# A change to a kernel

A Trainium2 kernel in Tile for eight cores. Each change is traced through the code before it is run; then its result is given, and at the end why.

## The inputs

From the reference program:

~~~python
D_MODEL = 1024
BATCH = 1
SEQ = 2048
DEPTH = 1
HEAD_DIM = 64
N_Q_HEADS = 16
N_KV_HEADS = 4
GROUP = N_Q_HEADS // N_KV_HEADS
ATTN_WIDTH = N_Q_HEADS * HEAD_DIM
KV_WIDTH = N_KV_HEADS * HEAD_DIM
WINDOW = 128
BLOCK = 128
ROT_DIM = HEAD_DIM // 4
ROPE_THETA = 500000.0
NEG_INF = -1e30
LRU_WIDTH = 1024
LRU_BLOCKS = 16
LRU_BLOCK_W = LRU_WIDTH // LRU_BLOCKS
CONV_W = 4
LRU_C = 8.0
MIX_WIDTH = ATTN_WIDTH + LRU_WIDTH
IN_DIM = ATTN_WIDTH + 2 * KV_WIDTH + ATTN_WIDTH + 2 * LRU_WIDTH
SPLITS = tuple(np.cumsum([ATTN_WIDTH, KV_WIDTH, KV_WIDTH, ATTN_WIDTH, LRU_WIDTH]).tolist())
EPS = 1e-6
kernel_name = "hymba_swa_sink_rglru_hybrid"
_drawn_inputs = setup_float32
def setup_float32(seed: int = 0) -> dict:
    key = jax.random.key(0)
    ks = jax.random.split(key, 16)
    f32 = jnp.float32
    x = jax.random.normal(ks[0], (BATCH, SEQ, D_MODEL), f32)
    ln_gain = 1.0 + 0.02 * jax.random.normal(ks[1], (DEPTH, D_MODEL), f32)
    w_in = jax.random.normal(ks[2], (DEPTH, D_MODEL, IN_DIM), f32) * D_MODEL ** -0.5
    sinks = 0.5 * jax.random.normal(ks[3], (DEPTH, N_Q_HEADS), f32)
    conv_w = jax.random.normal(ks[4], (DEPTH, CONV_W, LRU_WIDTH), f32) * CONV_W ** -0.5
    conv_b = 0.02 * jax.random.normal(ks[5], (DEPTH, LRU_WIDTH), f32)
    w_rgate = jax.random.normal(ks[6], (DEPTH, LRU_BLOCKS, LRU_BLOCK_W, LRU_BLOCK_W), f32) * LRU_BLOCK_W ** -0.5
    b_rgate = 0.02 * jax.random.normal(ks[7], (DEPTH, LRU_WIDTH), f32)
    w_igate = jax.random.normal(ks[8], (DEPTH, LRU_BLOCKS, LRU_BLOCK_W, LRU_BLOCK_W), f32) * LRU_BLOCK_W ** -0.5
    b_igate = 0.02 * jax.random.normal(ks[9], (DEPTH, LRU_WIDTH), f32)
    a0 = jax.random.uniform(ks[10], (DEPTH, LRU_WIDTH), f32, 0.9, 0.999)
    sig = a0 ** (1.0 / LRU_C)
    lru_lambda = jnp.log(sig) - jnp.log1p(-sig)
    attn_out_gain = 1.0 + 0.02 * jax.random.normal(ks[11], (DEPTH, ATTN_WIDTH), f32)
    lru_out_gain = 1.0 + 0.02 * jax.random.normal(ks[12], (DEPTH, LRU_WIDTH), f32)
    w_out = jax.random.normal(ks[13], (DEPTH, MIX_WIDTH, D_MODEL), f32) * MIX_WIDTH ** -0.5
    final_gain = 1.0 + 0.02 * jax.random.normal(ks[14], (D_MODEL,), f32)
    return {"x": x, "ln_gain": ln_gain, "w_in": w_in, "sinks": sinks,
            "conv_w": conv_w, "conv_b": conv_b, "w_rgate": w_rgate, "b_rgate": b_rgate,
            "w_igate": w_igate, "b_igate": b_igate, "lru_lambda": lru_lambda,
            "attn_out_gain": attn_out_gain, "lru_out_gain": lru_out_gain,
            "w_out": w_out, "final_gain": final_gain}
def setup_float32(seed=0):
    import zlib
    import numpy as np
    out = dict(_drawn_inputs(seed))
    spreads = {}
    factors = {'sinks': 8.0,
     'b_rgate': 8.0,
     'b_igate': 8.0,
     'attn_out_gain': 5.649,
     'lru_out_gain': 5.897,
     'final_gain': 2.871}
    for name, (base, spread) in spreads.items():
        noise = np.random.default_rng([zlib.crc32(name.encode()), seed]).standard_normal(out[name].shape)
        drawn = base * np.exp(spread * noise) if base else spread * noise
        out[name] = __import__('jax').numpy.asarray(drawn.astype(out[name].dtype))
    for name, factor in factors.items():
        out[name] = (out[name] * factor).astype(out[name].dtype)
    return out
def setup_inputs():
    return {k: jnp.asarray(v).astype(jnp.bfloat16) for k, v in setup_float32(0).items()}
~~~

## The kernel

This version passes the check below.

~~~python
from contextlib import ExitStack
import numpy as np
import ml_dtypes
import concourse.bass as bass
import concourse.tile as tile
from concourse.libnrt import PhysicalAddress, get_dma_mask_from_physical, logical_to_physical_core_id
from concourse import mybir
from concourse.masks import make_identity
BF = mybir.dt.bfloat16
F32 = mybir.dt.float32
U16 = mybir.dt.uint16
U32 = mybir.dt.uint32
ACT = mybir.ActivationFunctionType
ALU = mybir.AluOpType
AX = mybir.AxisListType
PSUM = bass.MemoryType.PSUM
NC8 = 8
D = 1024
S = 2048
T = S // NC8
HALO = 128
W = T + HALO
KC = D // 128
QO, KO, VO, GO, XO, LO = 0, 1024, 1280, 1536, 2560, 3584
EPS = 1e-6
NEG = -1e30
BF_NP = ml_dtypes.bfloat16
def input_shard_spec():
    return {}
def _tables():
    pos = np.arange(S, dtype=np.float64)
    inv = 500000.0 ** (-np.arange(0, 16, 2, dtype=np.float64) / 16)
    ang = pos[None, :] * inv[:, None]
    c, s = np.cos(ang), np.sin(ang)
    C = np.ones((64, HALO + S))
    Sn = np.zeros((64, HALO + S))
    C[0:8, HALO:] = c
    C[8:16, HALO:] = c
    Sn[0:8, HALO:] = -s
    Sn[8:16, HALO:] = s
    C = np.concatenate([C, C], 0)
    Sn = np.concatenate([Sn, Sn], 0)
    P = np.zeros((128, 128))
    for b in (0, 64):
        for d in range(8):
            P[b + 8 + d, b + d] = 1.0
            P[b + d, b + 8 + d] = 1.0
    F = np.zeros((NC8, 128, 18), np.float32)
    for p in range(NC8):
        for r in range(NC8):
            F[p, :, r] = 1.0 if r < p else 0.0
            F[p, :, 8 + r] = 0.0 if (r < p) else 1.0
        F[p, :, 8] = 0.0
        F[p, :, 16] = 0.0 if p == 0 else 1.0
        F[p, :, 17] = NEG if p == 0 else 0.0
    return C.astype(BF_NP), Sn.astype(BF_NP), P.astype(BF_NP), F
def kernel(tc, ins, outs):
    nc = tc.nc
    out = outs[0]
    Cn, Sn, Pn, Fn = _tables()
    tC = nc.inline_tensor(Cn, name="tab_cos")
    tS = nc.inline_tensor(Sn, name="tab_sin")
    tP = nc.inline_tensor(Pn, name="tab_perm")
    tF = nc.inline_tensor(Fn, name="tab_flags")
    V, A, G, PE = nc.vector, nc.scalar, nc.gpsimd, nc.tensor
    win = ins["w_in"][0].rearrange("(k p) n -> p k n", p=128)
    wout = ins["w_out"][0].rearrange("(k p) n -> p k n", p=128)
    x = ins["x"][0]
    groups = [list(range(NC8))]
    with (
        tc.tile_pool(name="const", bufs=1) as cp,
        tc.tile_pool(name="work", bufs=1) as wp,
        tc.tile_pool(name="rot", bufs=2) as rp,
        tc.tile_pool(name="pmm", bufs=3, space=PSUM) as pmm,
        tc.tile_pool(name="ptp", bufs=1, space=PSUM) as ptp,
        ExitStack() as stk,
        tc.manual_schedule(engines={mybir.EngineType.PE, mybir.EngineType.Activation, mybir.EngineType.DVE,
                                    mybir.EngineType.Pool, mybir.EngineType.SP}),
    ):
        pxp = stk.enter_context(tc.tile_pool(name="pxp", bufs=4, space=PSUM))
        grow = cp.tile([8, 128], BF, name="grow")
        nc.sync.dma_start(out=grow[:], in_=ins["ln_gain"][0].rearrange("(c p) -> c p", p=128))
        pid = nc.sync.partition_id()
        xs = [cp.tile([128, D], BF, name=f"xs{t}") for t in range(3)]
        pida = nc.scalar.partition_id()
        nc.scalar.dma_start(out=xs[1][:], in_=x[bass.ds(pida * T, 128), :])
        nc.sync.dma_start(out=xs[2][:], in_=x[bass.ds(pid * T + 128, 128), :])
        nc.sync.dma_start(out=xs[0][:], in_=x[bass.ds((pid * T + (S - HALO)) % S, 128), :])
        NV = 64
        vrow = cp.tile([NV, 128], BF, name="vrow")
        off = {}
        o = 0
        rows = {}
        vrow2 = cp.tile([16, 128], BF, name="vrow2")
        for n, c in [("conv_b", 8), ("b_rgate", 8), ("b_igate", 8), ("lru_lambda", 8)]:
            off[n] = o
            o += c
        off["conv_w"] = o
        def row(eng, n):
            eng.dma_start(out=vrow[off[n]:off[n] + 8, :], in_=ins[n][0].rearrange("(c p) -> c p", p=128))
        warm = cp.tile([128, 512], BF, name="warm")
        V.memset(warm[:], 0.0)
        dummy = cp.tile([128, 2], F32, name="dummy")
        V.memset(dummy[:], 0.0)
        A.activation(dummy[:, 0:1], dummy[:, 1:2], ACT.Softplus)
        row(nc.scalar, "b_rgate")
        nc.scalar.dma_start(out=vrow[o:o + 32, :], in_=ins["conv_w"][0].rearrange("t (c p) -> (t c) p", p=128))
        flags = cp.tile([128, 18], F32, name="flags")
        nc.sync.dma_start(out=flags[:], in_=tF[bass.ds(pid, 1), :, :].rearrange("a p n -> (a p) n"))
        wx = cp.tile([128, KC, D], BF, name="wx")
        wlr = cp.tile([128, KC, D], BF, name="wlr")
        for t, c0, i in [(wx, XO, 0), (wx, XO, 1), (wlr, LO, 0), (wx, XO, 2), (wlr, LO, 1), (wx, XO, 3), (wlr, LO, 2), (wlr, LO, 3)]:
            nc.sync.dma_start(out=t[:, :, i * 256:(i + 1) * 256], in_=win[:, :, c0 + i * 256:c0 + (i + 1) * 256])
        wl = {}
        def load_w(name, c0, cols):
            t = cp.tile([128, KC, cols], BF, name="w_" + name)
            nc.sync.dma_start(out=t[:], in_=win[:, :, c0:c0 + cols])
            wl[name] = t
        cosT = cp.tile([128, W], BF, name="cosT")
        sinT = cp.tile([128, W], BF, name="sinT")
        nc.sync.dma_start(out=cosT[:], in_=tC[:, bass.ds(pid * T, W)])
        nc.sync.dma_start(out=sinT[:], in_=tS[:, bass.ds(pid * T, W)])
        load_w("kv", KO, 512)
        load_w("q0", QO, 512)
        for i in range(2):
            load_w(f"g{i}", GO + i * 512, 512)
        load_w("q1", QO + 512, 512)
        wo = cp.tile([128, 16, D], BF, name="wo")
        for i in range(4):
            j = (i + 2) % 4
            nc.sync.dma_start(out=wo[:, 4 * j:4 * j + 4, :], in_=wout[:, 4 * j:4 * j + 4, :])
        ident = cp.tile([128, 128], BF, name="ident")
        make_identity(nc, ident[:])
        wrb = cp.tile([128, KC, 128], BF, name="wrb")
        wib = cp.tile([128, KC, 128], BF, name="wib")
        V.memset(wrb[:], 0.0)
        V.memset(wib[:], 0.0)
        mtmp = cp.tile([128, 128], F32, name="mtmp")
        V.memset(mtmp[:], 1.0)
        mcur = cp.tile([128, 128], BF, name="mcur")
        V.memset(mcur[:], 1.0)
        mhalf = cp.tile([128, 4], F32, name="mhalf")
        V.memset(mhalf[:], -0.5)
        ones = cp.tile([128, 1], BF, name="ones")
        V.memset(ones[:], 1.0)
        row(nc.gpsimd, "lru_lambda")
        row(nc.gpsimd, "b_igate")
        row(nc.gpsimd, "conv_b")
        for t, n in ((wrb, "w_rgate"), (wib, "w_igate")):
            src = ins[n][0].rearrange("(c two) i d -> two i c d", two=2)
            nc.gpsimd.dma_start(out=t[0:64, :, 0:64], in_=src[0])
            nc.gpsimd.dma_start(out=t[64:128, :, 64:128], in_=src[1])
        pw = pxp.tile([128, 512], F32, name="x")
        def warmup(n):
            for i in range(n):
                PE.matmul(pw[:], warm[:, 128:256], warm[:], start=True, stop=True)
        warmup(6)
        def expand(dst, srcvec, n):
            V.tensor_copy(dst[:], srcvec.unsqueeze(2).to_broadcast([128, 8, n]))
        pv = ptp.tile([128, 8], BF, name="tp")
        PE.transpose(pv[:], grow[:], ident[0:8, 0:8])
        warmup(7)
        gln = cp.tile([128, KC, 128], BF, name="gln")
        expand(gln, pv[:], 128)
        hT = cp.tile([128, KC, W], BF, name="hT")
        ss = cp.tile([128, 3], F32, name="ss")
        rr = cp.tile([128, 3], F32, name="rr")
        phs = {}
        def n_sq(t, on_dve=False):
            junk = wp.tile([128, D], BF, name="a" if on_dve else "junk")
            if on_dve:
                V.scalar_tensor_tensor(junk[:], xs[t][:], 1.0, xs[t][:], ALU.mult, ALU.mult, accum_out=ss[:, t:t + 1])
            else:
                A.activation(junk[:], xs[t][:], ACT.Square, accum_out=ss[:, t:t + 1])
        def n_r(t):
            G.tensor_scalar(ss[:, t:t + 1], ss[:, t:t + 1], 1.0 / D, EPS, ALU.mult, ALU.add)
            G.tensor_tensor(rr[:, t:t + 1], ss[:, t:t + 1], mhalf[:, 0:1], ALU.pow)
            if t == 0:
                G.tensor_tensor(rr[:, 0:1], rr[:, 0:1], flags[:, 16:17], ALU.mult)
        def n_h(t):
            h = wp.tile([128, D], BF, name=("sq", "iu", "w2")[t])
            V.tensor_scalar(h[:], xs[t][:], rr[:, t:t + 1], None, ALU.mult)
            ph = pmm.tile([128, KC, 128], BF, name="mm")
            for k in range(KC):
                PE.transpose(ph[:, k, :], h[:, k * 128:(k + 1) * 128], ident[:])
            warmup(1)
            phs[t] = ph
        def n_e(t):
            V.tensor_tensor(hT[:, :, t * 128:(t + 1) * 128], phs[t][:], gln[:], ALU.mult)
        n_sq(1)
        n_sq(2)
        n_sq(0, True)
        n_r(1)
        n_r(2)
        n_r(0)
        n_h(1)
        n_h(2)
        n_e(1)
        n_h(0)
        n_e(2)
        n_e(0)
        nc.gpsimd.dma_start(out=vrow2[0:8, :], in_=ins["lru_out_gain"][0].rearrange("(c p) -> c p", p=128))
        nc.gpsimd.dma_start(out=vrow2[8:16, :], in_=ins["attn_out_gain"][0].rearrange("(c p) -> c p", p=128))
        perm = cp.tile([128, 128], BF, name="perm")
        nc.gpsimd.dma_start(out=perm[:], in_=tP[:, :])
        sinkb = cp.tile([128, 16], BF, name="sinkb")
        nc.gpsimd.dma_start(out=sinkb[:], in_=ins["sinks"][0].partition_broadcast(128))
        fgb = cp.tile([128, D], BF, name="fgb")
        nc.gpsimd.dma_start(out=fgb[:], in_=ins["final_gain"][:].partition_broadcast(128))
        selm = cp.tile([128, 128], U32, name="selm")
        G.affine_select(out=mtmp[:], in_=mtmp[:], compare_op=ALU.is_gt, fill=0.0, base=0,
                        pattern=[[1, 128]], channel_multiplier=-1)
        G.affine_select(out=mcur[:], in_=mcur[:], compare_op=ALU.is_ge, fill=0.0, base=0,
                        pattern=[[1, 128]], channel_multiplier=-1)
        pv = ptp.tile([128, NV], BF, name="tp")
        PE.transpose(pv[:], vrow[:], ident[0:NV, 0:NV])
        vec = cp.tile([128, NV], F32, name="vec")
        A.copy(vec[:], pv[:])
        def vc(name, i):
            return vec[:, off[name] + i: off[name] + i + 1]
        hbr = cp.tile([128, 16], F32, name="hbr")
        sp = cp.tile([128, 8], F32, name="sp")
        A.activation(sp[:], vec[:, off["lru_lambda"]:off["lru_lambda"] + 8], ACT.Softplus, scale=-1.0)
        chn = cp.tile([128, 8], F32, name="chn")
        chp = cp.tile([128, 8], F32, name="chp")
        G.tensor_scalar(hbr[:], vec[:, off["b_rgate"]:off["b_rgate"] + 16], 0.5, None, ALU.mult)
        G.tensor_scalar(chn[:], sp[:], -4.0, None, ALU.mult)
        G.tensor_scalar(chp[:], sp[:], 4.0, None, ALU.mult)
        u = wp.tile([128, KC, T], BF, name="u")
        a = wp.tile([128, KC, T], F32, name="a")
        w2 = wp.tile([128, KC, T], F32, name="w2")
        iu = wp.tile([128, KC, T], BF, name="iu")
        sr = wp.tile([128, KC], F32, name="sr")
        sgl = wp.tile([128, KC, T], BF, name="sgl")
        xp, cv, trs, ys, ats, gls, tis = {}, {}, {}, {}, {}, {}, {}
        def x_part(c, lo, hi):
            for k in range(KC):
                PE.matmul(xp[c][:, lo:hi], wx[:, k, c * 128:c * 128 + 128], hT[:, k, HALO - 3 + lo:HALO - 3 + hi],
                          start=k == 0, stop=k == KC - 1)
        def x_ident(c):
            cv[c] = rp.tile([128, T], F32, name="cv")
            A.activation(cv[c][:], xp[c][:, 0:T], ACT.Identity, bias=vc("conv_b", c), scale=vc("conv_w", c))
        def x_tap(c, tap):
            dst = u[:, c, :] if tap == 3 else cv[c][:]
            V.scalar_tensor_tensor(dst, xp[c][:, tap:tap + T], vc("conv_w", tap * 8 + c), cv[c][:], ALU.mult, ALU.add)
        def gates(c):
            pg = pmm.tile([128, 2, T], F32, name="mm")
            PE.matmul(pg[:, 0, :], wrb[:, c, :], u[:, c, :], start=True, stop=True)
            PE.matmul(pg[:, 1, :], wib[:, c, :], u[:, c, :], start=True, stop=True)
            tr = trs[c] = rp.tile([128, T], F32, name="tr")
            A.activation(tr[:], pg[:, 0, :], ACT.Tanh, bias=hbr[:, c:c + 1], scale=0.5, accum_out=sr[:, c:c + 1])
            ti = rp.tile([128, T], BF, name="ti")
            A.activation(ti[:], pg[:, 1, :], ACT.Tanh, bias=hbr[:, 8 + c:9 + c], scale=0.5)
            if c >= 6:
                tis[c] = ti
            else:
                G.tensor_tensor(iu[:, c, :], ti[:], u[:, c, :], ALU.mult)
                G.tensor_tensor(iu[:, c, :], iu[:, c, :], u[:, c, :], ALU.add)
        def log_a(c):
            if c % 2 == 0:
                ys[c // 2] = rp.tile([128, 2, T], F32, name="y")
            V.tensor_scalar(ys[c // 2][:, c % 2, :], trs[c][:], 1.0, chn[:, c:c + 1], ALU.add, ALU.mult)
        def decay(P):
            y = ys[P]
            c2 = slice(2 * P, 2 * P + 2)
            A.activation(a[:, c2, :], y[:], ACT.Exp)
            th = rp.tile([128, 2, T], F32, name="th")
            A.activation(th[:], y[:], ACT.Tanh, scale=-1.0)
            a2 = rp.tile([128, 2, T], F32, name="a2")
            (V if P == 3 else G).tensor_tensor(a2[:], a[:, c2, :], a[:, c2, :], ALU.mult)
            ats[P] = (a2, th)
        def one_m(P):
            a2, th = ats[P]
            V.scalar_tensor_tensor(w2[:, 2 * P:2 * P + 2, :], a2[:], 1.0, th[:], ALU.add, ALU.mult)
        def g_lru(c):
            if c % 2 == 0:
                gls[c // 2] = pmm.tile([128, 2, T], F32, name="mm")
            for k in range(KC):
                PE.matmul(gls[c // 2][:, c % 2, :], wlr[:, k, c * 128:c * 128 + 128], hT[:, k, HALO:W],
                          start=k == 0, stop=k == KC - 1)
            if c % 2:
                A.copy(sgl[:, c - 1:c + 1, :], gls[c // 2][:])
        carry = wp.tile([128, 2, KC], F32, name="carry")
        tot = wp.tile([128, KC], F32, name="tot")
        for c in range(KC + 2):
            if 0 <= c - 2 < KC:
                log_a(c - 2)
                if c - 2 in tis:
                    V.scalar_tensor_tensor(iu[:, c - 2, :], tis[c - 2][:], 1.0, u[:, c - 2, :], ALU.add, ALU.mult)
            if c >= 4 and c % 2 == 0:
                one_m((c - 4) // 2)
            if c < KC:
                if c == 0:
                    for j in (0, 1):
                        xp[j] = pxp.tile([128, 512], F32, name="x")
                        x_part(j, 3, 131)
                    for j in (0, 1):
                        x_part(j, 131, 259)
                    for j in (0, 1):
                        x_part(j, 0, 3)
                elif c > 1:
                    xp[c] = pxp.tile([128, 512], F32, name="x")
                    x_part(c, 0, T + 3)
                x_ident(c)
                for tap in (1, 2, 3):
                    x_tap(c, tap)
            if c == KC + 1:
                V.scalar_tensor_tensor(tot[:], sr[:], float(T), chn[:], ALU.add, ALU.mult)
            if c >= 3 and c % 2:
                decay((c - 3) // 2)
            if 1 <= c <= KC:
                g_lru(c - 1)
                gates(c - 1)
        A.activation(carry[:, 0, :], tot[:], ACT.Exp)
        qT = cp.tile([128, 8, T], BF, name="w_qT")
        qs = {}
        def q_mm(c2):
            pm = pmm.tile([128, 2, T], F32, name="mm")
            for j in range(2):
                c = c2 * 2 + j
                for k in range(KC):
                    PE.matmul(pm[:, j, :], wl[f"q{c // 4}"][:, k, (c % 4) * 128:(c % 4) * 128 + 128], hT[:, k, HALO:W],
                              start=k == 0, stop=k == KC - 1)
            qr = rp.tile([128, 2, T], BF, name="y")
            A.copy(qr[:], pm[:])
            qs[c2] = qr
        def q_rope(c2, now=True):
            qr = qs[c2]
            if c2 < 2:
                pp = pxp.tile([128, 512], F32, name="x")
            else:
                pp = pmm.tile([128, 512], F32, name="mm")
            PE.matmul(pp[:], perm[:], qr[:].rearrange("p j t -> p (j t)"), start=True, stop=True)
            cb = cosT[:, HALO:W].unsqueeze(1).to_broadcast([128, 2, T])
            sb = sinT[:, HALO:W].unsqueeze(1).to_broadcast([128, 2, T])
            t1 = rp.tile([128, 2, T], BF, name="th")
            G.tensor_tensor(t1[:], qr[:], cb, ALU.mult)
            def rest():
                t2 = rp.tile([128, 2, T], BF, name="a2")
                V.tensor_tensor(t2[:], pp[:].rearrange("p (j t) -> p j t", j=2), sb, ALU.mult)
                V.tensor_tensor(qT[:, c2 * 2: c2 * 2 + 2, :], t1[:], t2[:], ALU.add)
            if now:
                rest()
            qs[c2] = rest
        kT = wp.tile([128, 4, W], BF, name="kT")
        for g2 in range(2):
            pm = pxp.tile([128, 512], F32, name="x")
            for k in range(KC):
                PE.matmul(pm[:, 0:W], wl["kv"][:, k, g2 * 128:(g2 + 1) * 128], hT[:, k, :], start=k == 0, stop=k == KC - 1)
            kr = wp.tile([128, W], BF, name=f"kr{g2}")
            V.tensor_copy(kr[:], pm[:, 0:W])
            ys[g2] = kr
        one_m(3)
        uu = wp.tile([128, KC, T], BF, name="sq")
        for hf in range(2):
            s4 = slice(hf * 4, hf * 4 + 4)
            A.activation(uu[:, s4], w2[:, s4], ACT.Sqrt, scale=0.25)
        vv = wp.tile([128, 3, 4, 65], BF, name="vv")
        G.memset(vv[:, :, :, 64:65], 1.0)
        vps = []
        for t in range(3):
            pm = pxp.tile([128, 512], F32, name="x")
            vps.append(pm)
            for k in range(KC):
                PE.matmul(pm[:, 0:256], hT[:, k, t * 128:(t + 1) * 128], wl["kv"][:, k, 256:512],
                          start=k == 0, stop=k == KC - 1)
        pv2 = ptp.tile([128, 16], BF, name="tp")
        PE.transpose(pv2[:], vrow2[:], ident[0:16, 0:16])
        vec2 = cp.tile([128, 16], F32, name="vec2")
        A.copy(vec2[:], pv2[:])
        gag = cp.tile([128, KC, 128], BF, name="gln")
        for hf in range(2):
            A.activation(sgl[:, hf * 4:hf * 4 + 4, :], sgl[:, hf * 4:hf * 4 + 4, :], ACT.Silu)
        for t in range(3):
            A.copy(vv[:, t, :, 0:64], vps[t][:, 0:256].rearrange("p (g d) -> p g d", g=4))
        for hf in range(2):
            s4 = slice(hf * 4, hf * 4 + 4)
            V.tensor_tensor(uu[:, s4], uu[:, s4], iu[:, s4], ALU.mult)
            for c in range(hf * 4, hf * 4 + 4):
                hl = rp.tile([128, T], F32, name="cv")
                V.tensor_tensor_scan(hl[:], a[:, c, :], uu[:, c, :], 0.0, ALU.mult, ALU.add)
                if c:
                    V.tensor_copy(carry[:, 1, c - 1:c], hp[:, T - 1:T])
                hp = hl
        V.tensor_copy(carry[:, 1, 7:8], hp[:, T - 1:T])
        allc = wp.tile([128, NC8, 2, KC], F32, name="allc")
        with tc.collective(replica_groups=groups, shared_outs=[allc[:]], sems=1) as cc:
            inc = cc.remote_dma_broadcast_einops(allc[:], carry[:], remote_sem=cc.sems[0],
                                                 repeat="R p a c -> S p R a c")
            cc.wait_inc(cc.sems[0], inc, acquire=[allc[:]])
        q_mm(0)
        q_mm(1)
        def k_rope(t):
            kr = ys[t][:, 0:W]
            pp = pxp.tile([128, 512], F32, name="x")
            PE.matmul(pp[:, 0:W], perm[:], kr, start=True, stop=True)
            t1 = rp.tile([128, 512], BF, name="th")[:, 0:W]
            V.tensor_tensor(t1, kr, cosT[:], ALU.mult)
            t2 = rp.tile([128, 512], BF, name="a2")[:, 0:W]
            V.tensor_tensor(t2, pp[:, 0:W], sinT[:], ALU.mult)
            for e in range(2):
                r = slice(e * 64, e * 64 + 64)
                V.tensor_tensor(kT[r, t * 2 + e, :], t1[r, :], t2[r, :], ALU.add)
                nc.sync.dma_start(out=kT[64 - e * 64:128 - e * 64, t * 2 + e, :], in_=kT[r, t * 2 + e, :])
        vd = wp.tile([128, 2, 4, 65], BF, name="vd")
        nsink = cp.tile([128, 16], F32, name="nsink")
        sga = cp.tile([128, 2, D], BF, name="w_sga")
        def g_attn(n, b):
            pm = pmm.tile([128, 512], F32, name="mm")
            for k in range(KC):
                PE.matmul(pm[:], hT[:, k, HALO + b * 128:HALO + (b + 1) * 128], wl[f"g{n}"][:, k, :],
                          start=k == 0, stop=k == KC - 1)
            A.activation(sga[:, b, n * 512:(n + 1) * 512], pm[:], ACT.Silu)
            for c in (8 + 4 * n + 2 * b, 9 + 4 * n + 2 * b):
                if c % 2:
                    A.activation(wo[:, c, :], wo[:, c, :], ACT.Copy, scale=vec2[:, c - 8:c - 7])
        k_rope(0)
        g_attn(0, 0)
        k_rope(1)
        V.tensor_tensor(vd[:], vv[:, 1:3], vv[:, 0:2], ALU.subtract)
        g_attn(0, 1)
        q_rope(0)
        V.tensor_scalar(nsink[:], sinkb[:], -1.0, None, ALU.mult)
        V.tensor_copy(selm[:], mtmp[:])
        g_attn(1, 0)
        q_rope(1, False)
        expand(gag, vec2[:, 8:16], 128)
        for c in (8, 10, 12, 14):
            G.tensor_scalar(wo[:, c, :], wo[:, c, :], vec2[:, c - 8:c - 7], None, ALU.mult)
        g_attn(1, 1)
        qs[1]()
        stk.close()
        pss = stk.enter_context(tc.tile_pool(name="pss", bufs=2, space=PSUM))
        ca = wp.tile([128, KC, NC8], F32, name="ca")
        ch = wp.tile([128, KC, NC8], F32, name="ch")
        m1 = flags[:, 0:8].unsqueeze(1).to_broadcast([128, KC, NC8])
        m2 = flags[:, 8:16].unsqueeze(1).to_broadcast([128, KC, NC8])
        hs = wp.tile([128, KC, NC8], F32, name="hs")
        yl = wp.tile([128, KC, T], BF, name="w2")
        ysq = wp.tile([128, KC, T], BF, name="iu")
        def carry_in():
            V.tensor_tensor(ca[:], allc[:, :, 0, :].rearrange("p r c -> p c r"), m1, ALU.mult)
            V.tensor_tensor(ch[:], allc[:, :, 1, :].rearrange("p r c -> p c r"), m1, ALU.mult)
            V.tensor_tensor(ca[:], ca[:], m2, ALU.add)
            V.memset(ca[:, :, 0:1], 0.0)
            V.tensor_tensor_scan(hs[:].rearrange("p c r -> p (c r)"), ca[:].rearrange("p c r -> p (c r)"),
                                 ch[:].rearrange("p c r -> p (c r)"), 0.0, ALU.mult, ALU.add)
            for c in range(KC):
                V.tensor_tensor_scan(yl[:, c, :], a[:, c, :], uu[:, c, :], hs[:, c, NC8 - 1:NC8], ALU.mult, ALU.add)
        def lru_gate(b):
            ts = slice(b * 128, (b + 1) * 128)
            V.tensor_tensor(yl[:, :, ts], yl[:, :, ts], sgl[:, :, ts], ALU.mult)
            A.activation(ysq[:, :, ts], yl[:, :, ts], ACT.Square)
        selb = selm[:].unsqueeze(1).to_broadcast([128, 4, 128])
        mcb = mcur[:].unsqueeze(1).to_broadcast([128, 4, 128])
        ya = wp.tile([128, 2, D], BF, name="sq")
        yaT = wp.tile([128, 2, 8, 128], BF, name="sgl")
        sa = wp.tile([128, 4], F32, name="sa")
        un = {}
        def att_a(i):
            b, g = divmod(i, 4)
            st = pss.tile([128, 4, 256], F32, name="s")
            for s in range(4):
                r = slice((s // 2) * 64, (s // 2) * 64 + 64)
                PE.matmul(st[:, s, :], qT[r, g * 2 + s % 2, b * 128:(b + 1) * 128],
                          kT[r, g, b * 128:b * 128 + 256], start=True, stop=True)
            if b == 0:
                A.activation(st[:, :, 0:128], st[:, :, 0:128], ACT.Identity, bias=flags[:, 17:18], scale=1.0)
            V.copy_predicated(st[:, :, 128:256], selb, st[:, :, 0:128])
            un[i] = st
        def att_max(i):
            nm = rp.tile([128, 4], F32, name="nm")
            V.tensor_reduce(nm[:], un[i][:, :, 128:256], axis=AX.X, op=ALU.max, negate=True)
            un[i] = (un[i], nm)
        def att_exp(i):
            b, g = divmod(i, 4)
            st, nm = un[i]
            nm2 = nm[:].rearrange("p (e j) -> p e j", e=2)
            V.scalar_tensor_tensor(nm2, nm2, 0.125, nsink[:, g * 4:g * 4 + 4].rearrange("p (j e) -> p e j", e=2), ALU.mult, ALU.min)
            es = rp.tile([128, 4], F32, name="es")
            G.tensor_tensor(es[:].rearrange("p (e j) -> p e j", e=2), nm2, sinkb[:, g * 4:g * 4 + 4].rearrange("p (j e) -> p e j", e=2), ALU.add)
            pr = rp.tile([128, 4, 128], BF, name="pr")
            for s in range(4):
                A.activation(pr[:, s, :], st[:, s, 128:256], ACT.Exp, bias=nm[:, s:s + 1], scale=0.125)
            A.activation(es[:], es[:], ACT.Exp)
            un[i] = (pr, es)
        def att_c(i):
            pr, es = un[i]
            pT = ptp.tile([128, 4, 128], BF, name="tp")
            for s in range(4):
                PE.transpose(pT[:, s, :], pr[:, s, :], ident[:])
            pa = rp.tile([128, 4, 128], BF, name="pa")
            pc = rp.tile([128, 4, 128], BF, name="pc")
            A.copy(pa[:], pT[:])
            un[i] = (pa, pc, es)
        def att_pc(i):
            pa, pc, es = un[i]
            V.tensor_tensor(pc[:], pa[:], mcb, ALU.mult)
        def att_d(i):
            b, g = divmod(i, 4)
            pa, pc, es = un[i]
            po = pmm.tile([128, 4, 65], F32, name="mm")
            for s in range(4):
                PE.matmul(po[:, s, :], pa[:, s, :], vv[:, b, g, :], start=True, stop=False)
                PE.matmul(po[:, s, :], pc[:, s, :], vd[:, b, g, :], start=False, stop=True)
            un[i] = (po, es)
        def att_e1(i):
            po, es = un[i]
            ri = rp.tile([128, 4], F32, name="ri")
            V.tensor_tensor(ri[:], po[:, :, 64], es[:], ALU.add)
            un[i] = (po, ri)
        def att_e2(i):
            b, g = divmod(i, 4)
            po, ri = un[i]
            V.reciprocal(ri[:], ri[:])
            gs = rp.tile([128, 4, 64], BF, name="gs")
            V.tensor_tensor(gs[:], po[:, :, 0:64], ri[:].unsqueeze(2).to_broadcast([128, 4, 64]), ALU.mult)
            hv = lambda ap: ap[:, b, g * 256:(g + 1) * 256].rearrange("p (j e d) -> p e j d", e=2, d=64)
            V.tensor_tensor(hv(ya), gs[:].rearrange("p (e j) d -> p e j d", e=2), hv(sga), ALU.mult)
        acc = wp.tile([128, 2, D], F32, name="a")
        fin = cp.tile([128, 2, D], BF, name="w_g1")
        every = [cp.tile([128, NC8, D], BF, name="wx"), cp.tile([128, NC8, D], BF, name="wlr")]
        fs = wp.tile([128, 6], F32, name="fs")
        sl = wp.tile([128, 2], F32, name="sl")
        def rstd(dst, src):
            G.tensor_scalar(dst, src, 1.0 / D, EPS, ALU.mult, ALU.add)
            G.tensor_tensor(dst, dst, mhalf[:, 0:1], ALU.pow)
        def lru_stat(b):
            ps = ptp.tile([128, 4], F32, name="tp")
            for c in range(KC):
                PE.matmul(ps[:, 0:1], ysq[:, c, b * 128:(b + 1) * 128], ones[:], start=c == 0, stop=c == KC - 1)
            V.tensor_copy(sl[:, b:b + 1], ps[:, 0:1])
            rstd(sl[:, b:b + 1], sl[:, b:b + 1])
        def lru_out(b, c0, cn):
            cs = slice(c0, c0 + cn)
            pm = pmm.tile([128, 512], F32, name="mm")
            for c in range(KC):
                PE.matmul(pm[:, 0:cn], yl[:, c, b * 128:(b + 1) * 128], wo[:, 8 + c, cs], start=c == 0, stop=c == KC - 1)
            def fin_acc():
                A.activation(acc[:, b, cs], pm[:, 0:cn], ACT.Copy, scale=sl[:, b:b + 1])
                G.tensor_tensor(acc[:, b, cs], acc[:, b, cs], xs[1 + b][:, cs], ALU.add)
            return fin_acc
        def ya_t(i):
            b, g = divmod(i, 4)
            pt2 = pmm.tile([128, 2, 128], BF, name="mm")
            for j in range(2):
                c = 2 * g + j
                PE.transpose(pt2[:, j, :], ya[:, b, c * 128:(c + 1) * 128], ident[:])
            V.tensor_tensor(yaT[:, b, 2 * g:2 * g + 2, :], pt2[:], gag[:, 2 * g:2 * g + 2, :], ALU.mult)
        def ya_stat(b):
            junk = wp.tile([128, D], BF, name="junk")
            A.activation(junk[:], ya[:, b, :], ACT.Square, accum_out=sa[:, b:b + 1])
            rstd(sa[:, b:b + 1], sa[:, b:b + 1])
        def att_out(b, c0, cn, i, part=None):
            cs = slice(c0, c0 + cn)
            pm = pmm.tile([128, 512], F32, name="mm")
            def mm(lo, hi):
                for c in range(lo, hi):
                    PE.matmul(pm[:, 0:cn], yaT[:, b, c, :], wo[:, c, cs], start=c == 0, stop=c == KC - 1)
            mm(0, KC if part is None else part)
            def fin_acc():
                if part is not None:
                    mm(part, KC)
                V.scalar_tensor_tensor(acc[:, b, cs], pm[:, 0:cn], sa[:, b:b + 1], acc[:, b, cs], ALU.mult, ALU.add)
                junk = wp.tile([128, D], BF, name="junk")
                A.activation(junk[:, 0:cn], acc[:, b, cs], ACT.Square, accum_out=fs[:, 3 * b + i:3 * b + i + 1])
            return fin_acc
        def scale_out(b, c0, cn):
            cs = slice(c0, c0 + cn)
            V.scalar_tensor_tensor(fin[:, b, cs], acc[:, b, cs], fs[:, 3 * b:3 * b + 1], fgb[:, cs], ALU.mult, ALU.mult)
        def send(cc, waves):
            for arm in tc.SwitchCoreId([mybir.EngineType.Pool], n=256):
                nid = arm.node_id_4 & 1
                me = arm.logical % 8
                first = arm.logical - me
                ph = [logical_to_physical_core_id(first + r, nid, trn_type="TRN2") for r in range(8)]
                masks = [get_dma_mask_from_physical(ph[r], ph[0]) for r in range(8)]
                pa = PhysicalAddress.from_phys(ph[0])
                if not me and waves[0][3] == 0:
                    cc.wait_entry_barrier(synchronizes=[e[:] for e in every])
                for b, c0, cn, slot in waves:
                    if me:
                        cc.remote_dma(every[b][:, me, c0:c0 + cn], fin[:, b, c0:c0 + cn], remote_sem=cc.sems[slot],
                                      pid=pa.pnc, routing_id=pa.rid, dma_engine_mask=masks[me])
                    else:
                        inc = sum(bin(masks[r]).count("1") for r in range(1, 8))
                        cc.wait_inc(cc.sems[slot], inc, acquire=[every[b][:, 1:8, c0:c0 + cn]])
        def store(waves):
            for b, c0, cn, _ in waves:
                nc.sync.dma_start(out=out[0][b * 128:(b + 1) * 128, c0:c0 + cn], in_=fin[:, b, c0:c0 + cn])
            with tc.If(pid == 0):
                for b, c0, cn, _ in waves:
                    nc.sync.dma_start(out=out[0].rearrange("(r t p) f -> t p r f", r=NC8, t=2, p=128)[b][:, 1:8, c0:c0 + cn],
                                      in_=every[b][:, 1:8, c0:c0 + cn])
        def step(i, F, G2=None):
            f = None
            att_c(i - 1)
            if i < 7:
                att_a(i + 1)
            if F:
                f = F()
            att_pc(i - 1)
            if i < 7:
                att_max(i + 1)
                att_exp(i + 1)
            if f:
                f()
            att_d(i - 1)
            att_e1(i - 1)
            if G2:
                G2()
            att_e2(i - 1)
            if i >= 2:
                ya_t(i - 2)
        w0 = [(0, 0, 1024, 0)]
        w1 = [(1, 0, 512, 1), (1, 512, 512, 2)]
        carry_in()
        att_a(0)
        q_mm(2)
        att_max(0)
        att_exp(0)
        lru_gate(0)
        att_a(1)
        q_rope(2)
        q_mm(3)
        att_max(1)
        att_exp(1)
        lru_gate(1)
        att_c(0)
        q_rope(3)
        att_a(2)
        f = lru_out(0, 0, 512)
        att_pc(0)
        att_max(2)
        att_exp(2)
        att_d(0)
        att_e1(0)
        att_e2(0)
        lru_stat(0)
        lru_stat(1)
        f()
        step(2, lambda: lru_out(0, 512, 512))
        step(3, lambda: lru_out(1, 0, 512))
        with tc.collective(replica_groups=groups, shared_outs=[every[0][:], every[1][:]], sems=3) as cc:
            step(4, lambda: lru_out(1, 512, 256))
            ya_t(3)
            ya_stat(0)
            f0 = att_out(0, 0, 512, 0)
            att_c(4)
            att_a(6)
            f1 = att_out(0, 512, 512, 1)
            att_pc(4)
            att_max(6)
            f0()
            att_exp(6)
            att_d(4)
            att_e1(4)
            f1()
            att_e2(4)
            V.tensor_tensor(fs[:, 0:1], fs[:, 0:1], fs[:, 1:2], ALU.add)
            rstd(fs[:, 0:1], fs[:, 0:1])
            att_c(5)
            att_a(7)
            f = lru_out(1, 768, 256)
            att_pc(5)
            scale_out(0, 0, 512)
            att_max(7)
            att_exp(7)
            scale_out(0, 512, 512)
            att_d(5)
            f()
            att_e1(5)
            att_e2(5)
            ya_t(4)
            send(cc, w0)
            store(w0)
            att_c(6)
            att_pc(6)
            ya_t(5)
            att_d(6)
            att_e1(6)
            att_e2(6)
            att_c(7)
            att_pc(7)
            ya_t(6)
            att_d(7)
            att_e1(7)
            att_e2(7)
            ya_stat(1)
            f0 = att_out(1, 0, 512, 0, 6)
            f1 = att_out(1, 512, 256, 1, 6)
            ya_t(7)
            f0()
            f1()
            V.tensor_tensor(fs[:, 3:4], fs[:, 3:4], fs[:, 4:5], ALU.add)
            G.tensor_scalar(fs[:, 3:4], fs[:, 3:4], 1.0 / D, EPS, ALU.mult, ALU.add)
            att_out(1, 768, 256, 2)()
            V.scalar_tensor_tensor(fs[:, 3:4], fs[:, 5:6], 1.0 / D, fs[:, 3:4], ALU.mult, ALU.add)
            G.tensor_tensor(fs[:, 3:4], fs[:, 3:4], mhalf[:, 0:1], ALU.pow)
            scale_out(1, 0, 512)
            scale_out(1, 512, 512)
            send(cc, w1)
            store(w1)
~~~

## The check

Each version is built for the chip and then run in the instruction-level simulator with its race detector on. The run must end, and the outputs must be finite and agree with the reference within bounds. A version can fail by a data race, a semaphore race, a deadlock, NaN or inf, wrong values, a read of memory that it has not written, or a refusal by the build. The simulator fills memory that was never written with NaN and refuses most reads of bytes that still belong to an earlier tile. Tile gives a tile its slot at its first write; tiles of one tag take their slots in the order in which the code first writes them, while other ready work may be reordered; a deadlock over slots is found when the kernel is built.

## Change 1, to the kernel above

~~~diff
--- before.py
+++ after.py
@@ -110,11 +110,13 @@
         wx = cp.tile([128, KC, D], BF, name="wx")
         wlr = cp.tile([128, KC, D], BF, name="wlr")
         for t, c0, i in [(wx, XO, 0), (wx, XO, 1), (wlr, LO, 0), (wx, XO, 2), (wlr, LO, 1), (wx, XO, 3), (wlr, LO, 2), (wlr, LO, 3)]:
-            nc.sync.dma_start(out=t[:, :, i * 256:(i + 1) * 256], in_=win[:, :, c0 + i * 256:c0 + (i + 1) * 256])
+            for k in range(0, KC, 4):
+                nc.sync.dma_start(out=t[:, k:k + 4, i * 256:(i + 1) * 256], in_=win[:, k:k + 4, c0 + i * 256:c0 + (i + 1) * 256])
         wl = {}
         def load_w(name, c0, cols):
             t = cp.tile([128, KC, cols], BF, name="w_" + name)
-            nc.sync.dma_start(out=t[:], in_=win[:, :, c0:c0 + cols])
+            for k in range(0, KC, 2):
+                nc.sync.dma_start(out=t[:, k:k + 2, :], in_=win[:, k:k + 2, c0:c0 + cols])
             wl[name] = t
         cosT = cp.tile([128, W], BF, name="cosT")
         sinT = cp.tile([128, W], BF, name="sinT")
@@ -126,9 +128,9 @@
             load_w(f"g{i}", GO + i * 512, 512)
         load_w("q1", QO + 512, 512)
         wo = cp.tile([128, 16, D], BF, name="wo")
-        for i in range(4):
-            j = (i + 2) % 4
-            nc.sync.dma_start(out=wo[:, 4 * j:4 * j + 4, :], in_=wout[:, 4 * j:4 * j + 4, :])
+        for i in range(16):
+            j = (i + 8) % 16
+            nc.sync.dma_start(out=wo[:, j:j + 1, :], in_=wout[:, j:j + 1, :])
         ident = cp.tile([128, 128], BF, name="ident")
         make_identity(nc, ident[:])
         wrb = cp.tile([128, KC, 128], BF, name="wrb")
@@ -411,9 +413,6 @@
                 PE.matmul(pm[:], hT[:, k, HALO + b * 128:HALO + (b + 1) * 128], wl[f"g{n}"][:, k, :],
                           start=k == 0, stop=k == KC - 1)
             A.activation(sga[:, b, n * 512:(n + 1) * 512], pm[:], ACT.Silu)
-            for c in (8 + 4 * n + 2 * b, 9 + 4 * n + 2 * b):
-                if c % 2:
-                    A.activation(wo[:, c, :], wo[:, c, :], ACT.Copy, scale=vec2[:, c - 8:c - 7])
         k_rope(0)
         g_attn(0, 0)
         k_rope(1)
@@ -425,10 +424,10 @@
         g_attn(1, 0)
         q_rope(1, False)
         expand(gag, vec2[:, 8:16], 128)
-        for c in (8, 10, 12, 14):
-            G.tensor_scalar(wo[:, c, :], wo[:, c, :], vec2[:, c - 8:c - 7], None, ALU.mult)
+        for c in range(8, 16):
+            V.tensor_scalar(wo[:, c, :], wo[:, c, :], vec2[:, c - 8:c - 7], None, ALU.mult)
         g_attn(1, 1)
-        qs[1]()
+        A.activation(dummy[:, 0:1], dummy[:, 1:2], ACT.Exp)
         stk.close()
         pss = stk.enter_context(tc.tile_pool(name="pss", bufs=2, space=PSUM))
         ca = wp.tile([128, KC, NC8], F32, name="ca")
@@ -478,7 +477,7 @@
             nm2 = nm[:].rearrange("p (e j) -> p e j", e=2)
             V.scalar_tensor_tensor(nm2, nm2, 0.125, nsink[:, g * 4:g * 4 + 4].rearrange("p (j e) -> p e j", e=2), ALU.mult, ALU.min)
             es = rp.tile([128, 4], F32, name="es")
-            G.tensor_tensor(es[:].rearrange("p (e j) -> p e j", e=2), nm2, sinkb[:, g * 4:g * 4 + 4].rearrange("p (j e) -> p e j", e=2), ALU.add)
+            V.tensor_tensor(es[:].rearrange("p (e j) -> p e j", e=2), nm2, sinkb[:, g * 4:g * 4 + 4].rearrange("p (j e) -> p e j", e=2), ALU.add)
             pr = rp.tile([128, 4, 128], BF, name="pr")
             for s in range(4):
                 A.activation(pr[:, s, :], st[:, s, 128:256], ACT.Exp, bias=nm[:, s:s + 1], scale=0.125)
@@ -615,6 +614,7 @@
         w0 = [(0, 0, 1024, 0)]
         w1 = [(1, 0, 512, 1), (1, 512, 512, 2)]
         carry_in()
+        qs[1]()
         att_a(0)
         q_mm(2)
         att_max(0)
~~~

### Trace

1. The hunks, in order.
 - wx/wlr loads: each of eight column slices becomes two DMAs over k 0:4 and 4:8, same tiles, SP queue.
 - `load_w`: one DMA becomes four over k pairs.
 - wo load: four DMAs of four rows become sixteen of one, j = (i+8)%16.
 - `g_attn`: the ACT scaling of odd wo chunks is removed.
 - Pool scaling of wo chunks 8, 10, 12, 14 becomes DVE scaling of 8..15.
 - `qs[1]()` leaves its place before `stk.close()`; an ACT Exp on `dummy` takes that place.
 - `att_exp`: the add into `es` moves from Pool to DVE.
 - `qs[1]()` reappears after `carry_in()`, after `pxp` is closed and `pss` opened. It touches pp (PSUM, tag x), t1 (tag th), t2 (tag a2) and qT[:, 2:4].

2. wx/wlr coverage. For i=0, k=0 writes t[:, 0:4, 0:256] from win[:, 0:4, c0:c0+256]; k=4 writes t[:, 4:8, 0:256]. For i=3 the columns are 768:1024. `range(0, KC, 4)` gives 0 and 4 with KC=8, so all eight k rows are filled. `x_part` reads wx[:, k, c*128...] for k 0..7, each covered. The partition axis is 128 on both sides and the last dimension is contiguous.

3. `load_w` coverage. k = 0, 2, 4, 6 writes pairs 0:2, 2:4, 4:6, 6:8, with `cols` = 512 in every call. Readers such as `wl["kv"][:, k, 256:512]` may now depend on several DMAs. Tile tracks these by access history and makes the semaphores, and the closure `wl[name] = t` still runs after the loop.

4. wo coverage. i=0 gives j=8, i=7 gives j=15, i=8 gives j=0, i=15 gives j=7. Every row 0..15 is written once, and chunks 8..15 arrive first. The shapes [128,1,1024] match on both sides. Each partition's row is 2048 bytes, far from the 65,535 descriptor limit per engine that the Trainium skill gives for HWDGE. More DMAs sit on SP, but each goes to a fresh region that no earlier tile holds, so none waits on later compute.

5. wo scaling. Before, odd c came from ACT: n=0,b=0 gives c=9; n=0,b=1 gives 11; n=1 gives 13 and 15. Pool did 8, 10, 12, 14. Now `for c in range(8, 16)` covers 8..15 once each. Is any chunk scaled twice or missed? The `if c % 2` block is gone together with the even loop, so neither happens. The scalar is vec2[:, 0:1] for c=8 to vec2[:, 7:8] for c=15, written by `A.copy(vec2[:], pv2[:])` earlier. vrow2 rows 0:8 hold lru_out_gain, which is the right gain. The VectorE page allows an fp32 [P,1] scalar with a bf16 tensor. In-place input and output overlap exactly, not partially, so the two-port hazard does not arise. The first reader is `lru_out(0, 0, 512)`, after the loop in the text.

6. The added ACT instruction. `A.activation(dummy[:, 0:1], dummy[:, 1:2], ACT.Exp)` reads a column set to zero by `V.memset(dummy[:], 0.0)`. It writes column 0, last written by the Softplus on the same engine. exp(0)=1 is finite and no one reads it. Its neighbours are the Silu of `g_attn(1, 1)` and the later Square of `lru_gate(0)`; no wait is tied to it.

7. `es` on DVE. `nm2` is written by the preceding `V.scalar_tensor_tensor`, then read by the add. This is a same-engine read-after-write, which the VectorE page says the DRAIN does not protect. Tile, however, creates all semaphores from its tracking, and neither instruction is inside a critical section. Both SBUF inputs start at partition 0, so the mixed-quadrant hang does not apply. Output es [128,2,2] matches nm2 [128,2,2] and the rearranged sinkb slice. `A.activation(es[:], es[:], ACT.Exp)` follows as before. The arithmetic is the same.

8. Moved `qs[1]()`: the data. Is qT[:, 2:4] written before it is read? `att_a(0)` has g=0 and reads qT chunks 0 and 1, written by `q_rope(0)`. `att_a(1)` has g=1 and reads chunks 2 and 3; it comes after `att_max(0)`, `att_exp(0)` and `lru_gate(0)`, hence after `qs[1]()`. The closure holds `pp`, `t1`, `sb` and c2=1 from its own call, so the later `q_rope(2)` cannot rebind them.

9. Its slots. Tag th is first written in the order k_rope 0, k_rope 1, q_rope 0, q_rope 1, then q_rope 2. With two slots q_rope 2 needs the one from q_rope 0, already read. Tag a2 has q_rope 1's t2 now written after `carry_in()`, still before that of q_rope 2. Neither tag changes order. Tag y: `q_mm(2)` takes the slot of `q_mm(0)`, whose last read was in `q_rope(0)`; no wait there involves `qs[1]`.

10. Its PSUM tile. `if c2 < 2: pp = pxp.tile([128, 512], F32, name="x")` puts pp in `pxp`. Banks: pmm 3 + ptp 1 + pxp 4 = 8. After close, `pss` has two tiles of 4*256*4 = 4096 bytes, or 4 banks, so it must reuse the four of pxp, pp's included. Now `V.tensor_tensor(t2[:], pp[:]..., sb, ALU.mult)` is traced after `stk.close()`. Does a tile of pss overwrite pp first? The first write to pss is the matmul in `att_a(0)`, which follows `qs[1]()` in the text. In program order pp is read out before st is written, and opening the pool by itself writes nothing.

11. Is that order enforced across PE and DVE? It needs the release of pp to count the late read. Tile's releases are generated after the trace, one per tile, and depend on all accessors; the read in `qs[1]()` is an accessor. On that rule the matmul waits for the DVE read, so neither a bank conflict nor a stale read follows. Whether the builder rejects a read through a closed pool is not shown by the printed lines, and the Trainium skill does not say. That uncertainty stays.

12. Does that wait make a cycle? PE at `att_a(0)` waits for DVE to finish `qs[1]()`. DVE must first finish `carry_in()`, which needs allc from the first collective. The collective sends carry, completed by `V.tensor_copy(carry[:, 1, 7:8], ...)` and by the Exp into carry[:, 0, :], both earlier. Other cores' sends depend only on the same early work. DVE's other inputs in `carry_in` are a, uu and flags, all complete before `att_a(0)`; yl reuses tag w2, last read by the Sqrt, also early. pp itself was filled by a matmul before `g_attn(1, 1)`. No edge leads from DVE back to `att_a(0)`, so the wait ends.

13. Weighing. The DMA splits cover every byte, the scaling is applied once, and the engine moves are legal. The riskiest new access is DVE reading pp after `stk.close()`. It is closed by `qs[1]()` standing before `att_a(0)`, with the tile's release depending on every accessor. The remaining doubt is a builder refusal or a release fixed at the close, which would give a refusal or an unordered bank reuse. The forecast is a pass with real doubt at that one place.

Verdict before the run: it passes the check (chance of passing: 62 in 100).

### Result

The version deadlocked.

~~~text
concourse.bass_interp.DeadlockException: Deadlock detected!
Tile tp_1065 (needed by I-1066, InstMatmult from kernel.py::530) is waiting for a slot of tag 'tp' (without tag= or offset=, a tile's tag is its name) of pool 'ptp' (bufs=1); all of that tag's slots are held by tp_1053.
Tile es_1030 (needed by I-1031, InstTensorTensor from kernel.py::480) is waiting for a slot of tag 'es' (without tag= or offset=, a tile's tag is its name) of pool 'rot' (bufs=2); all of that tag's slots are held by es_939, es_985.
If the tiles on a line above must be live at the same time, raise bufs= for their tag or give some of them another tag.
Core 0, ins I-1037, InstActivation from kernel.py::484 deadlocked waiting for instruction I-1031, InstTensorTensor from kernel.py::480 to complete in instruction I-1037
Core 0, ins I-1048, InstTensorTensor from kernel.py::509 deadlocked waiting for instruction I-1031, InstTensorTensor from kernel.py::480 to start in instruction I-1048
Core 0, ins I-1049, InstReciprocal from kernel.py::514 deadlocked waiting for instruction I-1048, InstTensorTensor from kernel.py::509 to complete in instruction I-1049
Core 0, ins I-1051, InstTensorTensor from kernel.py::516 deadlocked waiting for instruction I-1049, InstReciprocal from kernel.py::514 to complete in instruction I-1051
Core 0, ins I-1051, InstTensorTensor from kernel.py::516 deadlocked waiting for instruction I-1048, InstTensorTensor from kernel.py::509 to start in instruction I-1051
Core 0, ins I-1052, InstTensorTensor from kernel.py::518 deadlocked waiting for instruction I-1051, InstTensorTensor from kernel.py::516 to complete in instruction I-1052
Core 0, ins I-1062, InstTensorCopy from kernel.py::531 deadlocked waiting for instruction I-1052, InstTensorTensor from kernel.py::518 to start in instruction I-1062
Core 0, ins I-1063, InstTensorScalarPtr from kernel.py::525 deadlocked waiting for instruction I-1062, InstTensorCopy from kernel.py::531 to complete in instruction I-1063
[cut]
~~~

## Trying a fix

`es_1030` is the `es` of `att_exp(2)`, first written by I-1031 at line 480. The tag has two slots, held by `es_939` and `es_985`, those of `att_exp(0)` and `att_exp(1)`. The slot of `es_939` is freed only by the add into `ri` in `att_e1(0)`, I-1048 at line 509, which stands later and waits for I-1031 to start in DVE order. Change 1 made line 480 a DVE instruction, which closed that cycle; on Pool it could wait while DVE ran `att_e1(0)`. The `tp_1065` line follows: `lru_stat(0)`'s copy, I-1062, is stuck behind. The list is cut. Three `es` tiles overlap at each later `att_exp(i + 2)` too. A repair must provide a third slot; names by parity do so at the sole allocation and keep the add on DVE.

~~~diff
--- before.py
+++ after.py
@@ -477,5 +477,5 @@
             nm2 = nm[:].rearrange("p (e j) -> p e j", e=2)
             V.scalar_tensor_tensor(nm2, nm2, 0.125, nsink[:, g * 4:g * 4 + 4].rearrange("p (j e) -> p e j", e=2), ALU.mult, ALU.min)
-            es = rp.tile([128, 4], F32, name="es")
+            es = rp.tile([128, 4], F32, name=f"es{i % 2}")
             V.tensor_tensor(es[:].rearrange("p (e j) -> p e j", e=2), nm2, sinkb[:, g * 4:g * 4 + 4].rearrange("p (j e) -> p e j", e=2), ALU.add)
             pr = rp.tile([128, 4, 128], BF, name="pr")
~~~

Each parity name has two slots, so `att_exp(i)` reuses the slot of `es` i-4, whose `att_e1` is already earlier in DVE order. That covers every step up to 7. The extra space is two padded 16-byte tiles per partition, against roughly 3 KiB left. `nm` is freed by the ACT exponentials before its reuse. The main remaining risk is a second fault hidden so far, chiefly the read of `pp` after `stk.close()`; its release should count that read. Chance of passing: 86 in 100.

The patched version passed the check.

The run confirms that `es` was short of slots, and that reading `pp` after `stk.close()` passes the check; the patched version was not run on a chip. The patch cures the fault and adds no order. It gives up one more pair of small slots in `rot` and no part of the change. `es` is allocated in one place, so no other place needs mending. A third slot is not the only possible repair, as the try says it is: the add could go back to Pool, where its wait held up no DVE instruction that had to free the slot, at the price of that part of the change. The DMA splits were not tested alone.

## Why change 1 failed

The rule is that a tile's first write waits for a free slot of its tag, and that under `tc.manual_schedule` an engine keeps its written order, so it cannot run ahead to the read that would free the slot. The first half comes from the check and the message, the second from the code and the message's "to start". Before the change, `G.tensor_tensor` put that wait on Pool, and the freeing read stood on DVE.

On a chip. The build stops while the instructions are being ordered, so no program exists and nothing reaches a chip.

The trace in hindsight. Step 7 went wrong. It judged the `es` add by the nearby read-after-write, quadrants and arithmetic, closing on "The arithmetic is the same", and never counted `es` slots. Step 9 counted only th, a2 and y. Writing out the DVE order would have shown it: `att_exp(0)`, `att_exp(1)`, `att_exp(2)`, then `att_e1(0)`. `step` repeats the pattern, with `att_exp(i + 1)` ahead of `att_e1(i - 1)`.

Step 6 misnames a neighbour: the next ACT instruction in the text is the Identity in `att_a(0)`, not the Square of `lru_gate(0)`.

Step 13's "the engine moves are legal" carries the omission of step 7 forward. Steps 11 and 13 put the main doubt on reading `pp` after `stk.close()`. The patched version leaves the moved `qs[1]()` alone and passed, so the builder does not refuse that read and the simulator finds no fault in it. Steps 8, 10 and 12, on its data, its banks and its waits, hold.

To carry over. When a tile's first write moves to another engine under a manual schedule, count the live tiles of its tag at that write, and check that no access needed to free a slot stands later on the same engine or waits for something that does.
